# A change to a kernel

A Trainium2 kernel in raw Bass. Each change is traced through the code before it is run; then its result is given, and at the end why.

## The inputs

From the reference program:

~~~python
D_MODEL = 1024
BATCH = 1
SEQ = 1024
DEPTH = 1
DEC_BATCH = 8
DEC_SEQ = 8
PAST_LEN = 1024
PAGE_SIZE = 128
HEAD_DIM = 64
NSA_HEADS = 8
NSA_KV_HEADS = 2
NSA_GROUP = NSA_HEADS // NSA_KV_HEADS
NSA_W = NSA_HEADS * HEAD_DIM
NSA_KV_W = NSA_KV_HEADS * HEAD_DIM
CMP_LEN = 32
CMP_STRIDE = 16
CMP_HID = 128
SLC_BLOCK = 64
SLC_TOPK = 16
WINDOW = 512
RET_HEADS = 4
RET_W = RET_HEADS * HEAD_DIM
RET_CHUNK = 64
MEM_HEADS = 4
MEM_W = MEM_HEADS * HEAD_DIM
N_MEM = 256
MIX_W = NSA_W + RET_W + MEM_W
IN_SIZES = (NSA_W, 2 * NSA_KV_W, 2 * NSA_KV_W, 2 * NSA_KV_W, 3 * NSA_HEADS, NSA_W, RET_W, RET_W, RET_W, RET_W, MEM_W, MEM_W)
IN_W = 2 * NSA_W + 6 * NSA_KV_W + 3 * NSA_HEADS + 4 * RET_W + 2 * MEM_W
Q_BLOCK = 128
ROPE_BASE = 10000.0
EPS = 1e-6
NEG_INF = -1e30
SCALE = HEAD_DIM ** -0.5
kernel_name = 'hymba_nsa_retention_decoder_step'
_drawn_inputs = setup_inputs
def setup_inputs(seed: int = 0) -> dict:
    key = jax.random.key(seed)
    ks = jax.random.split(key, 24)
    f32 = jnp.float32
    nrm = lambda k, s, sc: jax.random.normal(k, s, f32) * sc
    n_pages = PAST_LEN // PAGE_SIZE
    n_used = DEC_BATCH * n_pages
    n_pool = n_used + n_used // 4
    wb = min(WINDOW, PAST_LEN)
    page_table = jax.random.permutation(ks[8], n_pool)[:n_used].reshape(DEC_BATCH, n_pages).astype(jnp.int32)
    return {
        'x_prompt': nrm(ks[0], (BATCH, SEQ, D_MODEL), 1.0),
        'mem_prompt': nrm(ks[1], (BATCH, N_MEM, D_MODEL), 1.0),
        'x_sample': nrm(ks[2], (DEC_BATCH, DEC_SEQ, D_MODEL), 1.0),
        'cache_nsa_cmp': nrm(ks[3], (DEPTH, n_pool, PAGE_SIZE, 2, NSA_KV_HEADS, HEAD_DIM), 1.0),
        'cache_nsa_slc': nrm(ks[4], (DEPTH, n_pool, PAGE_SIZE, 2, NSA_KV_HEADS, HEAD_DIM), 1.0),
        'cache_nsa_win': nrm(ks[5], (DEPTH, DEC_BATCH, wb, 2, NSA_KV_HEADS, HEAD_DIM), 1.0),
        'state_ret': nrm(ks[6], (DEPTH, DEC_BATCH, RET_HEADS, HEAD_DIM, HEAD_DIM), 1.0),
        'cache_mem': nrm(ks[7], (DEPTH, DEC_BATCH, N_MEM, 2, MEM_HEADS, HEAD_DIM), 1.0),
        'page_table': page_table,
        'ln_mix': 1.0 + nrm(ks[9], (DEPTH, D_MODEL), 0.05),
        'w_in': nrm(ks[10], (DEPTH, D_MODEL, IN_W), D_MODEL ** -0.5),
        'cmp_pe': nrm(ks[11], (DEPTH, 2, CMP_LEN, HEAD_DIM), 0.1),
        'cmp_w1': nrm(ks[12], (DEPTH, 2, CMP_LEN * HEAD_DIM, CMP_HID), (CMP_LEN * HEAD_DIM) ** -0.5),
        'cmp_b1': nrm(ks[13], (DEPTH, 2, CMP_HID), 0.02),
        'cmp_w2': nrm(ks[14], (DEPTH, 2, CMP_HID, HEAD_DIM), CMP_HID ** -0.5),
        'ret_gn': 1.0 + nrm(ks[15], (DEPTH, RET_W), 0.05),
        'ln_mem': 1.0 + nrm(ks[16], (DEPTH, D_MODEL), 0.05),
        'w_mem_kv': nrm(ks[17], (DEPTH, D_MODEL, 2 * MEM_W), D_MODEL ** -0.5),
        'w_out': nrm(ks[18], (DEPTH, MIX_W, D_MODEL), MIX_W ** -0.5),
        'ln_final': 1.0 + nrm(ks[19], (D_MODEL,), 0.05),
    }
def setup_inputs(seed=0):
    import zlib
    import numpy as np
    out = dict(_drawn_inputs(seed))
    spreads = {}
    factors = {'cache_nsa_cmp': 2.764,
     'cache_nsa_slc': 4.878,
     'cmp_pe': 5.637,
     'cmp_b1': 8.0,
     'ret_gn': 4.299,
     'cache_mem': 3.24}
    for name, (base, spread) in spreads.items():
        noise = np.random.default_rng([zlib.crc32(name.encode()), seed]).standard_normal(out[name].shape)
        drawn = base * np.exp(spread * noise) if base else spread * noise
        out[name] = jnp.asarray(drawn.astype(out[name].dtype))
    for name, factor in factors.items():
        out[name] = (out[name] * factor).astype(out[name].dtype)
    return out
~~~

## The kernel

This version passes the check below. Parts that the changes do not touch are left out, as marked.

~~~python
import numpy as np
import concourse.bass as bass
from concourse import mybir
F32 = mybir.dt.float32
F32R = mybir.dt.float32r
BF16 = mybir.dt.bfloat16
I32 = mybir.dt.int32
ALU = mybir.AluOpType
ACT = mybir.ActivationFunctionType
AX = mybir.AxisListType
D = 1024
T = 1024
NDB, DS = 8, 8
NS_TOK = NDB * DS
# ... lines 15 to 17 left out
QT = T // 128
NT = QT + 1
NM = 256
WIN = 512
INW = 3352
KT = D // 128
SCALE = HD ** -0.5
EPS = 1e-6
NEG = -1e30
C_QN, C_KVC, C_KVS, C_KVW, C_G, C_ZN, C_QR, C_ZR, C_QM, C_ZM = 0, 512, 768, 1024, 1280, 1304, 1816, 2584, 2840, 3096
CHUNKS = [(0, 512, 256), (0, 768, 256), (0, 1816, 256), (0, 2072, 256), (0, 2328, 256), (0, 1024, 280), (1, 0, 256), (0, 0, 256),
# ... lines 29 to 31 left out
def tile_rows(n):
    return NS_TOK if n == QT else 128
def tile_col(n):
    return 128 * n if n <= QT else T + NS_TOK + 128 * (n - NT)
# ... lines 36 to 76 left out
M_CAUSAL, M_TAIL, M_CMP, M_NEW, M_WINH = 0, 128, 256, 256 + 64 * QT, 256 + 64 * QT + 256
M_W = M_WINH + 8
class Region:
    def __init__(self, nc, at, tag):
        self.nc, self.at, self.tag = nc, at, tag
    def __call__(self, name, shape, dt=F32):
# ... lines 83 to 88 left out
        self.eng, self.sem, self.n = eng, sem, 0
    def do(self, ins):
        self.n += 1
        ins.then_inc(self.sem, 1)
    def wait(self):
        self.eng.wait_ge(self.sem, self.n)
    def step(self, ins):
        self.do(ins)
        self.wait()
def build(nc, io):
# ... lines 99 to 101 left out
    def S(name):
        if name not in sem:
            sem[name] = nc.alloc_semaphore(name)
        return sem[name]
    hD = nc.dram_tensor("h_scratch", [T + NS_TOK, INW], F32, kind="Internal").ap()
# ... lines 107 to 115 left out
    w_n = [n for _, _, n in CHUNKS]
# ... lines 117 to 124 stand in the diff
    colc = fix("colc", [128, 19])
    KCs = fix("KCs", [128, NDB, 64])
# ... lines 127 to 131 left out
    small = fix("small", [128, 160])
# ... lines 133 to 136 left out
    WMAX = 280
    HST = 4
    ra = Region(nc, arena, "a_")
# ... lines 140 to 145 stand in the diff
    xs = [ra(f"xs{i}", [128, D]) for i in range(2)]
    gb = ra("gb", [128, 2, D])
    x_end = ra.at
    psum = nc.alloc_psum_tensor("psum", [128, 8 * 512], F32)
# ... lines 150 to 194 left out
    NPT = 6
    rp = Region(nc, arena, "p_")
    split_at = rp.at
    QA = [rp(f"QA{i}", [128, 12, 128], F32R) for i in range(2)]
    qb1_at = rp.at
    rp.at += 12 * 128 * 4
    QB = [rp("QB0", [128, 12, 128], F32R), nc.alloc_sbuf_tensor_at("p_QB1", [128, 12, 128], F32R, offset=qb1_at)]
    assert rp.at <= split_at + 2 * (4 * 4 * WMAX) + 2 * (KT * 4 * WMAX) and qb1_at + 12 * 128 * 4 >= split_at + 2 * (4 * 4 * WMAX) + KT * 4 * WMAX
    P = [rp(f"P{i}", [128, T]) for i in range(2)]
    ssum = rp("ssum", [128, 2, 28])
    gw = rp("gw", [128, 2, 28])
    nb = rp("nb", [128, NNB])
# ... lines 207 to 212 stand in the diff
    qd1 = rp("qd1", [128, 12, 2, HD])
# ... lines 214 to 217 left out
    maskb = rp("maskb", [128, M_W], BF16)
# ... lines 219 to 233 left out
    SG = ru("SG", [128, 2, NPG, 256])
    MK = nc.alloc_sbuf_tensor_at("s_MK", [128, 4, 2, 512], F32, offset=sg_at)
    wg_at = ru.at
    WG = ru("WG", [128, 2, 4, 256])
    ru.at = wg_at + 4 * 2 * 512 * 4
# ... lines 239 to 246 left out
    PC = ru("PC", [128, 64])
    pw_at = ru.at
    PW = ru("PW", [128, WIN + 64])
# ... lines 250 to 266 left out
    sc = ru("sc", [128, 2, 14])
# ... lines 268 to 275 left out
    dwraw = [rd(f"wraw{i}", [128, 4, 512]) for i in range(2)]
    dwhi = [rd(f"whi{i}", [128, KT, 512], F32R) for i in range(2)]
    dwlo = [rd(f"wlo{i}", [128, KT, 512], F32R) for i in range(2)]
    gf = rd("gf", [128, D])
# ... lines 280 to 282 left out
    dxh = [rd(f"xh{i}", [128, KT, 128], F32R) for i in range(2)]
    dxl = [rd(f"xl{i}", [128, KT, 128], F32R) for i in range(2)]
    xr = [rd(f"xr{i}", [128, D]) for i in range(2)]
    assert rd.at <= split_at + 4 * 12 * 128 * 4
    rd = Region(nc, ks_at, "d_")
    yt = [rd(f"yt{i}", [128, D]) for i in range(2)]
    yo = [rd(f"yo{i}", [128, D]) for i in range(2)]
# ... lines 290 to 295 left out
    MEM_CHUNKS = (6, 8)
# ... lines 297 to 328 left out
        groups = [[("pe", 0)], [("split", ("c", 1))]]
# ... lines 330 to 361 left out
    proj_jobs, b_steps = trunk()
    ring = [e for what, e in b_steps if what == "split"]
    ring_at = {e: 2 * k for k, e in enumerate(ring)}
    def by_act(j):
        return j in ACT_CHUNKS
    def evac_count(q, act):
        return sum(by_act(j) == act for j, _ in proj_jobs[:q + 1])
    def wait_evac(eng, q):
        act = by_act(proj_jobs[q][0])
        eng.wait_ge(S("h_evac_act") if act else S("h_evac_dve"), evac_count(q, act))
# ... lines 372 to 381 left out
        (kind, j), half = ring[m // 2], m % 2
# ... lines 383 to 391 left out
        kind, j = e
# ... lines 393 to 396 left out
    def split_hi(act, e):
        for half in range(2):
# ... lines 399 to 404 left out
            raw, hi, _ = split_views(e, half)
            nc.scalar.copy(hi, raw).then_inc(S("w_hi"), 1)
    def split_lo(dve, e):
        for half in range(2):
# ... lines 409 to 417 stand in the diff
    def job_out(q):
        j, t = proj_jobs[q]
        return psum[0:tile_rows(t), 512 * (q % 4):512 * (q % 4) + w_n[j]]
# ... lines 421 to 427 stand in the diff
                sp.wait_ge(S("x_scaled"), n - 1)
            sp.dma_start(xraw[n % 2][0:tile_rows(n), :], x_rows[n]).then_inc(S(f"x_in{n % 2}"), 16)
        load_x(0)
        sp.dma_start(gb[:, 0, :], io["ln_mix"].to_broadcast([128, D])).then_inc(S("gain_in"), 16)
        load_raw(sp, 0)
# ... lines 433 to 444 stand in the diff
            elif what == "x_end":
                sp.wait_ge(S("x_scaled"), NT + 2)
# ... lines 447 to 502 left out
        rows = slice(128 * i, 128 * i + 128)
# ... lines 504 to 510 left out
    def pool_trunk(pool):
        ch = Link(pool, S("r_pool"))
        pool.wait_ge(S("x_scaled"), 3)
        pool.dma_start(pD[:, :, 0:1], io["page_table"].rearrange("b (p o q) -> (b p) o q", o=1, q=1).to_broadcast([NDB * NPG, NPG, 1]), allow_slow_non_contiguous=True).then_inc(S("row_in"), 16)
# ... lines 515 to 521 stand in the diff
        ch.step(pool.tensor_copy(rowi[1][:], rowf[:]))
        for what, n in b_steps:
# ... lines 524 to 589 left out
    def pe_trunk(pe):
        def project(q):
# ... lines 592 to 594 left out
            if j == 0 or (j in MEM_CHUNKS and q == first_job[j]):
                pe.wait_ge(S("x_lo"), 2 * (NT + 2 if j else t + 1))
# ... lines 597 to 603 stand in the diff
            r = irows(item(idx)[0])
# ... lines 605 to 646 left out
        for what, n in b_steps:
# ... lines 648 to 710 left out
        rows, other = slice(64 * kv, 64 * kv + 64), slice(64 - 64 * kv, 128 - 64 * kv)
        return KM[rows, kv::2, :], KM[other, kv::2, :], psum[rows, 2048:2560].rearrange("p (h m) -> p h m", h=2)
    def act_trunk(act):
# ... lines 714 to 717 left out
        for what, n in b_steps:
# ... lines 719 to 726 left out
            elif what == "x_end":
                hi(NT + 1)
            elif what == "split":
# ... lines 730 to 741 stand in the diff
# ... lines 742 to 789 left out
    def dve_trunk(dve):
        ch = Link(dve, S("x_dve"))
# ... lines 792 to 812 left out
        for what, n in b_steps:
            if what == "x":
# ... lines 815 to 818 left out
                ch.step(nc.vector.reciprocal(small[0:r, 48 + n:49 + n], small[0:r, 32 + n:33 + n]))
# ... lines 820 to 829 stand in the diff
                lo(n)
            elif what == "x_end":
# ... lines 832 to 837 stand in the diff
                if n >= HST:
                    dve.wait_ge(S(f"h_out{n % HST}"), 16 * (n // HST))
                nc.vector.tensor_copy(hst[n % HST][0:tile_rows(t), 0:w_n[j]], job_out(n)).then_inc(S("h_evac_dve"), 1)
# ... lines 841 to 1020 left out
    UN = 18
    SM = 28
    NG = 5
# ... lines 1024 to 1026 left out
    S_CHUNKS = [[(0, 128), (1, 128), (2, 128), (3, 128)], [(4, 128), (5, 128), (6, 128), (7, 128)],
                [(8, 128), (9, 128), (10, 128), (11, 128)], [(T_NEWS, 64), (T_NEWW, 64), (T_CMP, 64)]]
    D_ORDER = [QT] + list(range(QT))
    def numbers(g):
# ... lines 1031 to 1037 stand in the diff
        g, j = l // 4, l % 2
        h, k0 = g + 4 * j, 0 if l % 4 < 2 else max(0, i - WIN // 128)
        n = 128 * (i + 1 - k0)
        halves = [(base, n)] if n <= 512 else [(base, n // 2), (base + 512, n // 2)]
        if l % 4 < 2:
            return [(6 * g + j, 6 * g + j, 0, h, 0, n, halves, 0)]
        return [(6 * g + 2 + 2 * j, 6 * g + 2 + j, 1, h, k0, n, halves, 0), (6 * g + 3 + 2 * j, 6 * g + 4 + j, 2, h, 0, 64, [(base + 512 + 448, 64)], 640)]
    def tiles_of(v):
        return [(a, k, min(128, s[5])) for a, s in enumerate(softmaxes(v)) for k in range((s[5] + 127) // 128)]
    def sample_groups():
        groups = [[("t", ("sq",))]]
        for g in range(2):
# ... lines 1050 to 1064 stand in the diff
        act_of, turn, ranks = [], [0], {}
        def add(c):
            kind = c[0]
            copied = kind in ("p", "mk", "mt", "kt", "st")
            act_of.append(turn[0] % 2 == 0 if copied else kind == "sw")
            turn[0] += copied
            chunks.append(c)
            steps.append(("t", len(chunks) - 1))
# ... lines 1073 to 1084 left out
        def pv():
            pair = waiting.pop(0)
            steps.append(("pv", pair))
            v = chunks[pair[1]][1]
            a, k, _ = chunks[pair[1]][2][-1]
            if v % UN in (3, 7, 11, 15, 17) and a == 1 and 128 * (k + 1) >= softmaxes(v)[a][5]:
                n = NG * (v // UN) + (v % UN) // 4
                steps.append(("ot", n))
                outs.append([n, 0])
        groups = sample_groups()
        first = 4
# ... lines 1096 to 1098 left out
        for v in range(NV):
# ... lines 1100 to 1102 left out
            tiles = tiles_of(v)
# ... lines 1104 to 1116 stand in the diff
                steps.append(("load_z", i + 1))
            if i + 1 < QT and l in (9, 11, 13):
# ... lines 1119 to 1158 left out
        return sum(test(k) for k in range(c))
# ... lines 1160 to 1177 left out
    for what, n in p_steps:
# ... lines 1179 to 1184 left out
        at, n = s[6][0]
# ... lines 1186 to 1192 left out
    def wait_norm(eng, n):
# ... lines 1194 to 1199 stand in the diff
        def load_mem(g):
# ... lines 1201 to 1221 left out
        for what, n in p_steps:
# ... lines 1223 to 1237 left out
            elif what == "load_w":
# ... lines 1239 to 1245 stand in the diff
                if n == 0:
                    sp.wait_ge(S("p_tr"), q_last[QT - 1] + 1)
# ... lines 1248 to 1253 left out
            elif what == "load_x":
                t = D_ORDER[n]
# ... lines 1256 to 1265 stand in the diff
        if k < 12:
            return PW[:, 128 * (k - 8):128 * (k - 8) + w]
        return {T_NEWS: PSl[:, 1024:1088], T_NEWW: PW[:, 512:576], T_CMP: PC[:, 0:64]}[k]
# ... lines 1269 to 1302 stand in the diff
        def pair_scores(out, p, keys):
# ... lines 1304 to 1314 left out
                pe.wait_ge(S("p_exp"), sm_count(v) - len(sms) + 1 + tiles[-1][0])
# ... lines 1316 to 1417 left out
        def pv(pair):
            v = p_chunks[pair[0]][1]
            i, l = v // UN, v % UN
            if pair[0] == p_index[0]:
                pe.wait_ge(S("p_v"), 48)
            wait_chunks_read(pe, pair)
            if l >= 16:
                sides = [[(p, k, 128) for p, (a, k, _) in enumerate(p_chunks[pair[0]][2]) if a == j] for j in range(2)]
            else:
                sides = [[(p, k, w) for p, (_, k, w) in enumerate(p_chunks[pair[0]][2])]] * 2
            for m in range(len(sides[0])):
                for j in range(2):
                    p, k, w = sides[j][m]
                    vj = v if l >= 16 else v + j
                    a = j if l >= 16 else p_chunks[pair[j]][2][p][0]
                    _, num, b, h, k0, keys = softmaxes(vj)[a][0:6]
                    g = NG * i + num // 6
                    if j == 0 and k == 0 and num in (0, 6, 12, 18, 24) and g >= 1:
                        pe.wait_ge(S("p_ot"), g)
                    at = 512 * 7 + 128 * ((num - numbers(num // 6).start) // 2)
                    kv = HD * (h // 4)
                    val = VM[:, k, HD * h:HD * h + HD] if b == 3 else VC[0:w, NDB, kv:kv + HD] if b == 2 else V[:, b, k0 + k, kv:kv + HD]
                    i_mm = nc.tensor.matmul(psum[64 * j:64 * j + 64, at:at + 128], val, PTs[p_rank[pair[j]] % NPT][0:w, 128 * p:128 * p + 128],
# ... lines 1441 to 1461 stand in the diff
            elif what == "t":
# ... lines 1463 to 1467 left out
    def pt_copy(eng, copy, c, sem):
# ... lines 1469 to 1474 stand in the diff
    def sample_copy(eng, copy, c, sem):
        kind, src = p_chunks[c], bank(4 + c % 3)
# ... lines 1477 to 1486 left out
        else:
            part = S_CHUNKS[kind[2]]
            w, n = part[0][1], len(part)
            copy(PTS[0:w, part[0][0]:part[0][0] + n, :], src[0:w, 0:128 * n].rearrange("p (j c) -> p j c", j=n)).then_inc(sem, 1)
    def split_dst(c, lo):
# ... lines 1492 to 1498 stand in the diff
        return bank(4 + c % 3).rearrange("p (j c) -> p j c", j=4)[:, :, 0:r]
    kv_rows = lambda c: hD[0:T, c:c + 256]
    kv_new = lambda c: hD[T:T + NS_TOK, c:c + 256]
    kv_copies = [(io["new_cmp_p"][0, 0].rearrange("t a k d -> t (a k d)"), kv_rows(C_KVC)),
                 (io["new_slc_p"][0, 0].rearrange("t a k d -> t (a k d)"), kv_rows(C_KVS)),
                 (io["new_win_p"][0, 0].rearrange("t a k d -> t (a k d)"), kv_rows(C_KVW)[T - WIN:T]),
                 (io["new_cmp_s"][0].rearrange("b t a k d -> (b t) (a k d)"), kv_new(C_KVC)),
# ... lines 1506 to 1511 stand in the diff
            dst = (PC[:, 0:63], PW[:], PSl[:])[j]
            nc.scalar.activation(dst, dst, ACT.Exp, bias=snb[:, 4 + j:5 + j], scale=SCALE, accum_out=ssm[:, 4 + j:5 + j]).then_inc(S("s_exp"), 1)
        for what, n in p_steps:
# ... lines 1515 to 1528 left out
            elif what == "t":
                kind = p_chunks[n]
                if kind[0] in "qx":
                    act.wait_ge(S("p_tr"), n + 1)
                    if kind[0] == "q" and kind[1] >= 2:
                        act.wait_ge(S("p_qk"), UN * (kind[1] - 1))
# ... lines 1535 to 1541 stand in the diff
                        nc.scalar.copy(split_dst(n, False), split_src(n)).then_inc(S("p_shi"), 1)
# ... lines 1543 to 1566 left out
                sample_exp(n, 1)
# ... lines 1568 to 1594 stand in the diff
            for s in softmaxes(v):
                g = SM * i + s[0]
                if g >= NNB:
# ... lines 1598 to 1614 stand in the diff
                                    w.rearrange("p (u o) -> p u o", o=1).to_broadcast([128, n_g, HD]), ALU.mult).then_inc(S("pt_dve"), 1)
        def sample_top(j, of, count, sem):
# ... lines 1617 to 1619 left out
        def sample_chunk(c):
# ... lines 1621 to 1663 left out
            else:
# ... lines 1665 to 1673 left out
                nc.vector.scalar_tensor_tensor(out=t[:], in0=oh[:, :, 1], scalar=colc[:, 5:6], in1=t[:], op0=ALU.mult, op1=ALU.add).then_inc(S("pt_dve"), 1)
                wait_chunk_read(dve, c)
# ... lines 1676 to 1683 stand in the diff
                if kind in "qx":
# ... lines 1685 to 1690 left out
                elif not chunk_act(n):
# ... lines 1692 to 1697 left out
                    else:
# ... lines 1699 to 1704 stand in the diff
# ... lines 1705 to 1708 left out
            elif what == "ms":
                wait_chunk_read(dve, place["ss", n, 1])
# ... lines 1711 to 1735 stand in the diff
        ch.do(pool.tensor_tensor(zs[:, 512:768], OC[0:NS_TOK, QT], zs[:, 512:768], ALU.mult))
# ... lines 1737 to 1740 left out
    def pool_mix_tile(pool, ch, i):
        z = zt[i % 2]
        on = Oi[:, 0:24].rearrange("p (g b j) d -> p b g (j d)", b=3, j=2)
        ch.do(pool.tensor_tensor(z[:, 512:768], OC[:, i], z[:, 512:768], ALU.mult))
        ch.do(pool.tensor_tensor(z[:, 768:1024], Oi[:, 24:28].rearrange("p h d -> p (h d)"), z[:, 768:1024], ALU.mult))
        ch.step(pool.tensor_tensor(on[:, 0], on[:, 0], on[:, 1], ALU.add))
# ... lines 1747 to 1752 stand in the diff
        wait_stored(pool, len(proj_jobs) - 1)
        def load_z(i):
            rows = slice(128 * i, 128 * i + 128)
# ... lines 1756 to 1758 left out
            for o, c, n in ((0, C_ZN, 512), (512, C_ZR, 256), (768, C_ZM, 256)):
# ... lines 1760 to 1765 stand in the diff
# ... lines 1766 to 1768 left out
        for what, n in p_steps:
# ... lines 1770 to 1781 left out
            elif what == "norm" and n % NG == NG - 1:
# ... lines 1783 to 1787 left out
# ... lines 1788 to 1793 stand in the diff
                g = gs[:].rearrange("p (r h o) -> p h r o", r=3, o=1).to_broadcast([NS_TOK, 8, 3, HD])
                ch.step(pool.tensor_tensor(on_s[:], on_s[:], g, ALU.mult))
# ... lines 1796 to 1806 stand in the diff
# ... lines 1807 to 1836 left out
    arrays, io = {}, {}
# ... lines 1838 to 1840 left out
        io[name] = nc.dram_tensor(f"in_{name}", a.shape, mybir.dt.from_np(a.dtype), kind="ExternalInput").ap()
    for name, shape in _OUTS:
        io[name] = nc.dram_tensor(f"out_{name}", shape, F32, kind="ExternalOutput").ap()
# ... lines 1844 to 1846 left out
~~~

## The check

Each version is built for the chip and then run in the instruction-level simulator with its race detector on. The run must end, and the outputs must be finite and agree with the reference within bounds. A version can fail by a data race, a semaphore race, a deadlock, NaN or inf, wrong values, a read of memory that it has not written, or a refusal by the build. The simulator fills memory that was never written with NaN and refuses most reads of bytes that still belong to an earlier tile.

## Change 1, to the kernel above

~~~diff
--- before.py
+++ after.py
@@ -117,8 +117,8 @@
     new_mem = io["new_mem"][0, 0].rearrange("m a h d -> m (a h d)")
     fix = Region(nc, BASE, "f_")
     NCOL = T + NS_TOK + 2 * 128
-    xhi = fix("xhi", [128, KT, NCOL], F32R)
-    xlo = fix("xlo", [128, KT, NCOL], F32R)
+    xhi = fix("xhi", [128, KT, NCOL + NS_TOK], F32R)
+    xlo = fix("xlo", [128, KT, NCOL - NS_TOK], F32R)
     ident_at = fix.at
     ident = fix("ident", [128, 128])
     identb = fix("identb", [128, 128], BF16)
@@ -140,6 +140,7 @@
     wraw = [ra(f"wraw{i}", [128, 4 * WMAX]) for i in range(2)]
     whi = [ra(f"whi{i}", [128, KT, WMAX], F32R) for i in range(2)]
     wlo = [ra(f"wlo{i}", [128, KT, WMAX], F32R) for i in range(2)]
+    hst_at = ra.at
     hst = [ra(f"hst{i}", [128, WMAX]) for i in range(HST)]
     z_at = ra.at
     xraw = [ra(f"xraw{i}", [128, D]) for i in range(2)]
@@ -207,6 +208,7 @@
     rw = rp("rw", [128, 2, 8])
     zt = [rp(f"zt{i}", [128, D]) for i in range(2)]
     gt = [rp(f"gt{i}", [128, 24]) for i in range(2)]
+    pt_at = rp.at
     PTs = [rp(f"PT{i}", [128, 512]) for i in range(NPT - 1)]
     assert rp.at >= z_at, (rp.at, z_at)
     qd1_at = rp.at
@@ -409,9 +411,14 @@
             dve.wait_ge(S("w_hi"), ring_at[e] + half + 1)
             raw, hi, lo = split_views(e, half)
             nc.vector.tensor_tensor(lo, raw, hi.bitcast(F32), ALU.subtract).then_inc(S("w_split"), 1)
-    def mm3(out, jw, k, n, col, rows, first, last):
-        hi, lo = xhi[:, k, col:col + rows], xlo[:, k, col:col + rows]
+    def mm3(out, jw, k, n, t, first, last):
         wh, wl = whi[jw][:, k, 0:n], wlo[jw][:, k, 0:n]
+        if t == QT:
+            both = xhi[:, k, T:T + 2 * NS_TOK]
+            nc.tensor.matmul(out, both, wh, start=first, stop=False)
+            return nc.tensor.matmul(out, both, wl, start=False, stop=last)
+        ch, cl = tile_col(t) + (NS_TOK if t > QT else 0), tile_col(t) - (NS_TOK if t > QT else 0)
+        hi, lo = xhi[:, k, ch:ch + 128], xlo[:, k, cl:cl + 128]
         nc.tensor.matmul(out, hi, wh, start=first, stop=False)
         nc.tensor.matmul(out, hi, wl, start=False, stop=False)
         return nc.tensor.matmul(out, lo, wh, start=False, stop=last)
@@ -421,7 +428,8 @@
     def x_src(n, g):
         return bank(4 + (2 * n + g) % 4).rearrange("p (k c) -> p k c", k=4)[:, :, 0:tile_rows(n)]
     def x_split(n, g, dst):
-        return dst[:, 4 * g:4 * g + 4, tile_col(n):tile_col(n) + tile_rows(n)]
+        at = tile_col(n) + (NS_TOK if n > QT and dst is xhi or n == QT and dst is xlo else -NS_TOK if n > QT else 0)
+        return (xhi if n == QT else dst)[:, 4 * g:4 * g + 4, at:at + tile_rows(n)]
     def sp_trunk(sp):
         def load_x(n):
             if n >= 2:
@@ -433,12 +441,13 @@
         sp.dma_start(ident[:], io["c_ident"]).then_inc(S("ident_in"), 16)
         load_raw(sp, 1)
         load_x(1)
-        sp.dma_start(gb[:, 1, :], io["ln_mem"].to_broadcast([128, D])).then_inc(S("const_in"), 16)
         sp.dma_start(colc[:], io["c_col"]).then_inc(S("const_in"), 16)
         sp.dma_start(pt[:], io["page_table"].rearrange("b p -> (b p)").rearrange("(a n) -> a n", a=1)).then_inc(S("const_in"), 16)
         for what, n in b_steps:
             if what == "x" and n + 2 < NT + 2:
                 load_x(n + 2)
+                if n == 2:
+                    sp.dma_start(gb[:, 1, :], io["ln_mem"].to_broadcast([128, D])).then_inc(S("gain_m"), 16)
             elif what == "split" and n in (("w", 0), ("w", 1), ("c", 0), ("w", 2)) or what == "load_w":
                 load_raw(sp, ring_at[n] + 2)
                 load_raw(sp, ring_at[n] + 3)
@@ -515,7 +524,7 @@
         pool.wait_ge(S("row_in"), 16)
         pool.dma_start(rowi[0][:], pD[:, :, 0].rearrange("(u j) c -> (j c) u", u=NDB // 2), allow_slow_non_contiguous=True).then_inc(S("row_in"), 16)
         pool.wait_ge(S("row_in"), 32)
-        pool.wait_ge(S("const_in"), 48)
+        pool.wait_ge(S("const_in"), 32)
         ch.step(pool.tensor_copy(rowf[:], rowi[0][:]))
         ch.step(pool.tensor_scalar(rowf[:], rowf[:], float(NPG), None, ALU.mult))
         ch.step(pool.tensor_tensor(rowf[:], rowf[:], colc[:, 18:19].to_broadcast([128, NDB // 2]), ALU.add))
@@ -597,7 +606,7 @@
             if q >= 4:
                 wait_evac(pe, q - 4)
             for k in range(KT):
-                l = mm3(job_out(q), j % 2, k, w_n[j], tile_col(t), tile_rows(t), k == 0, k == KT - 1)
+                l = mm3(psum[:, 512 * (q % 4):512 * (q % 4) + w_n[j]], j % 2, k, w_n[j], t, k == 0, k == KT - 1)
             l.then_inc(S("h_mm"), 1)
         def regions(c):
             idx, g = c // 4, c % 4
@@ -730,12 +739,17 @@
                 split_hi(act, n)
             elif what == "ev" and by_act(proj_jobs[n][0]):
                 j, t = proj_jobs[n]
-                act.wait_ge(S("h_mm"), n + 1)
-                if n >= HST:
-                    act.wait_ge(S(f"h_out{n % HST}"), 16 * (n // HST))
                 src, dst = job_out(n), hst[n % HST][0:tile_rows(t)]
+                if t == QT:
+                    act.wait_ge(S("h_fold"), sum(by_act(k) and u == QT for k, u in proj_jobs[:n + 1]))
+                    src = dst[:, 0:w_n[j]]
+                else:
+                    act.wait_ge(S("h_mm"), n + 1)
+                    if n >= HST:
+                        act.wait_ge(S(f"h_out{n % HST}"), 16 * (n // HST))
                 if j == 5:
-                    nc.scalar.copy(dst[:, 0:256], src[:, 0:256]).then_inc(S("h_part"), 1)
+                    if t != QT:
+                        nc.scalar.copy(dst[:, 0:256], src[:, 0:256]).then_inc(S("h_part"), 1)
                     nc.scalar.activation(dst[:, 256:280], src[:, 256:280], ACT.Sigmoid).then_inc(S("h_evac_act"), 1)
                 else:
                     nc.scalar.activation(dst[:, 0:256], src, ACT.Silu).then_inc(S("h_evac_act"), 1)
@@ -820,10 +834,12 @@
                 rsqrt_polish(dve, ch, small[0:r, 48 + n:49 + n], small[0:r, 16 + n:17 + n], small[0:r, 64 + n:65 + n])
                 if n >= 2:
                     dve.wait_ge(S("x_tr"), 2 * (n - 1))
+                if n == NT:
+                    dve.wait_ge(S("gain_m"), 16)
                 nc.vector.scalar_tensor_tensor(out=xs[n % 2][0:r, :], in0=xraw[n % 2][0:r, :], scalar=small[0:r, 48 + n:49 + n],
                                                in1=gb[0:r, int(n >= NT), :], op0=ALU.mult, op1=ALU.mult).then_inc(S("x_scaled"), 1)
                 if n == 1:
-                    dve.wait_ge(S("const_in"), 48)
+                    dve.wait_ge(S("const_in"), 32)
                     dve.wait_ge(S("ident_in"), 16)
                     nc.vector.tensor_copy(identb[:], ident[:]).then_inc(S("identb"), 1)
             elif what == "hl":
@@ -832,6 +848,14 @@
                 lo(NT + 1)
             elif what == "split":
                 split_lo(dve, n)
+            elif what == "ev" and proj_jobs[n][1] == QT:
+                j = proj_jobs[n][0]
+                dve.wait_ge(S("h_mm"), n + 1)
+                if n >= HST:
+                    dve.wait_ge(S(f"h_out{n % HST}"), 16 * (n // HST))
+                dst, at = hst[n % HST][0:NS_TOK, 0:w_n[j]], 512 * (n % 4)
+                ch.step(nc.vector.tensor_copy(dst, psum[NS_TOK:2 * NS_TOK, at:at + w_n[j]]))
+                nc.vector.tensor_tensor(dst, dst, job_out(n), ALU.add).then_inc(S("h_fold") if by_act(j) else S("h_evac_dve"), 1)
             elif what == "ev" and not by_act(proj_jobs[n][0]):
                 j, t = proj_jobs[n]
                 dve.wait_ge(S("h_mm"), n + 1)
@@ -1031,7 +1055,7 @@
         return slice(6 * g, min(6 * g + 6, SM))
     def softmaxes(v):
         i, l = v // UN, v % UN
-        base = 1024 * (v % 2)
+        base = 1024 * ((v + 1) % 2)
         if l >= 16:
             m = l - 16
             return [(24 + 2 * m + j, 24 + 2 * m + j, 3, 2 * m + j, 0, NM, [(base + 512 * j, NM)], 256 * j) for j in range(2)]
@@ -1050,15 +1074,15 @@
             groups += [[("t", ("mk", b))] for b in range(4 * g, 4 * g + 4)]
             groups += [[("t", ("mq", g))], [("me", g)], [("t", ("mt", g))], [], [("t", ("mv", g)), *([("load_pair", 0)] if g == 1 else [])], [("store_mem", g)]]
         for p in range(NPAIR):
-            groups += [[("t", ("sc", p))], [("ec", p)], [("nc", p)], [], [("t", ("si", p))]]
+            groups += [[("t", ("sc", p))], [("ec", p)], [("nc", p)], [], [("t", ("si", p))]] + ([[], []] if p == 0 else [])
             groups += [[("t", ("kt", p, c))] for c in (4, 5)]
             groups += [[("t", ("sw", p))], [("mw", p), ("t", ("kt", p, 0))], [("ew", p), ("t", ("kt", p, 2))], [("t", ("ss", p, 0))],
-                       [("t", ("kt", p, 1))], [("t", ("kt", p, 3))], [("t", ("st", p, 2))], [("t", ("ss", p, 1))], [("ms", p)], [("es", p)],
+                       [("t", ("kt", p, 1))], [("t", ("kt", p, 3))], [("t", ("ss", p, 1))], [("ms", p)], [("es", p)], [("t", ("st", p, 2))],
                        [("t", ("st", p, 3))], [("t", ("st", p, 0))], [("t", ("st", p, 1))], [("t", ("sv", p))] + ([("load_pair", p + 1)] if p + 1 < NPAIR else []),
                        [("store_pair", p)]]
         groups += [[("load_fin", 0)], [], [("fin", 0)], [], [], [("load_w", 0)], [("load_w", 1)], [], []]
         for m in range(4):
-            groups += [[("w_hi", m)], [("w_lo", m)] + ([("load_w", m + 2)] if m < 2 else []), []]
+            groups += [[("w_hi", 2 * m)], [("w_lo", 2 * m), ("w_hi", 2 * m + 1)], [("w_lo", 2 * m + 1)] + ([("load_w", m + 2)] if m < 2 else [])]
         return groups
     def schedule():
         chunks, steps, waiting, outs = [], [], [], []
@@ -1104,13 +1128,13 @@
             mine = []
             for f in range(0, len(tiles), 4):
                 mine.append(add_p(v, tiles[f:f + 4]))
-                if waiting and ranks[waiting[0][1]] + 2 <= ranks[mine[-1]]:
-                    pv()
                 if l >= 16:
                     waiting.append((mine[-1], mine[-1]))
                 elif l % 2:
                     waiting.append((partner[len(mine) - 1], mine[-1]))
             partner = mine
+            while waiting and (l % 2 == 0 or l >= 16) and waiting[0][1] not in mine:
+                pv()
             if v + 2 < NV:
                 steps.append(("sm", v + 2))
             if i >= 1 and i + 1 < QT and l == 5:
@@ -1194,6 +1218,12 @@
         eng.wait_ge(S("pt_dve"), chunks_final_dve(place["o", n]))
     def mix_done(t):
         return (S("s_mxo"), 16) if t == QT else (S(f"p_mxo{t % 2}"), 16 * (t // 2 + 1))
+    def y_half(of, n, jj):
+        return of[n % 2][0:tile_rows(D_ORDER[n]), 512 * jj:512 * jj + 512]
+    def y_out(n, jj):
+        t = D_ORDER[n]
+        dst = io["y_prompt"][0, 128 * t:128 * t + 128, :] if t < QT else io["y_sample"].rearrange("b s d -> (b s) d")
+        return dst[:, 512 * jj:512 * jj + 512]
     def sp_attend(sp):
         wait_stored(sp, len(proj_jobs) - 1)
         srows = hD[T:T + NS_TOK, :]
@@ -1239,7 +1269,7 @@
                 if n == 0:
                     sp.wait_ge(S("s_mxo"), 16)
                 if n >= 2:
-                    sp.wait_ge(S("dw_split"), n - 1)
+                    sp.wait_ge(S("dw_split"), 2 * (n - 1))
                 sp.dma_start(dwraw[n % 2][:], wo_src[n // 2][:, 4 * (n % 2):4 * (n % 2) + 4, :]).then_inc(S(f"dw_in{n % 2}"), 16)
             elif what == "load_m":
                 t = D_ORDER[n]
@@ -1256,10 +1286,13 @@
                 if n == 0:
                     sp.wait_ge(S("p_qk"), NV)
                 if n >= 2:
-                    sp.wait_ge(S("d_sum"), n - 1)
+                    sp.wait_ge(S("d_sum"), 2 * (n - 1))
                 sp.dma_start(xr[n % 2][0:tile_rows(t)], x_rows[t]).then_inc(S(f"d_x{n % 2}"), 16)
+            elif what == "y":
+                sp.wait_ge(S("d_y"), 2 * n + 1)
+                sp.dma_start(y_out(n, 0), y_half(yo, n, 0)).then_inc(S(f"y_out{n % 2}"), 16)
         for i in range(2):
-            sp.wait_ge(S(f"y_out{i}"), 16 * len(range(i, NT, 2)))
+            sp.wait_ge(S(f"y_out{i}"), 32 * len(range(i, NT, 2)))
     def s_prob(k, w):
         if k < 8:
             return PSl[:, 128 * k:128 * k + w]
@@ -1269,34 +1302,42 @@
     def pe_attend(pe):
         pe.wait_ge(S("p_klo"), 10)
         pe.wait_ge(S("p_maskb"), 1)
-        wait_evac(pe, max(q for q, (j, _) in enumerate(proj_jobs) if by_act(j)))
         wait_evac(pe, max(q for q, (j, _) in enumerate(proj_jobs) if not by_act(j)))
+        last = len(proj_jobs) - 1
+        assert last % 4 == 0 and all(by_act(j) for j, _ in proj_jobs[last - 3:])
         def qk(v):
             i = v // UN
+            if v < 2:
+                wait_evac(pe, last - 1 + v)
             if v == 0:
                 pe.wait_ge(S("q0_lo"), 3)
             elif v % UN == 0:
                 pe.wait_ge(S("pt_dve"), chunks_final_dve(q_last[i]))
             if v >= 2:
                 pe.wait_ge(S("p_exp"), sm_count(v - 2))
-            for s in softmaxes(v):
-                _, _, b, h, k0, n, views, _ = s
+            masked = set()
+            for _, _, b, h, k0, n, views, _ in softmaxes(v):
                 for a, (at, w) in enumerate(views):
+                    if b == 2:
+                        om, m_at = psum[:, at:at + w], M_CMP + 64 * i
+                    elif b == 1 and i >= WIN // 128 and a == 0:
+                        om, m_at = psum[:, at:at + 128], M_TAIL
+                    elif b < 2 and a == len(views) - 1:
+                        om, m_at = psum[:, at + w - 128:at + w], M_CAUSAL
+                    else:
+                        continue
+                    fresh = at // 512 not in masked
+                    masked.add(at // 512)
+                    nc.tensor.matmul(om, identb[:], maskb[:, m_at:m_at + om.shape[1]], start=fresh, stop=False, skip_group_check=True)
+            for _, _, b, h, k0, n, views, _ in softmaxes(v):
+                for at, w in views:
+                    a = (at - views[0][0]) // 512
                     o = psum[:, at:at + w]
                     keys = slice(128 * k0 + w * a, 128 * k0 + w * a + w)
                     k = KM[:, h, keys] if b == 3 else KCp[:, h // 4, :] if b == 2 else KS[:, b, h // 4, keys]
-                    masks = []
-                    if b == 2:
-                        masks.append((o, M_CMP + 64 * i))
-                    if b == 1 and i >= WIN // 128 and a == 0:
-                        masks.append((o[:, 0:128], M_TAIL))
-                    if b < 2 and a == len(views) - 1:
-                        masks.append((o[:, w - 128:w], M_CAUSAL))
                     hq = h if b < 3 else 8 + h
-                    nc.tensor.matmul(o, QA[i % 2][:, hq, :], k, start=True, stop=False)
-                    l = nc.tensor.matmul(o, QB[i % 2][:, hq, :], k, start=False, stop=not masks)
-                    for n_m, (om, m_at) in enumerate(masks):
-                        l = nc.tensor.matmul(om, identb[:], maskb[:, m_at:m_at + om.shape[1]], start=False, stop=n_m == len(masks) - 1)
+                    nc.tensor.matmul(o, QA[i % 2][:, hq, :], k, start=at // 512 not in masked, stop=False, skip_group_check=True)
+                    l = nc.tensor.matmul(o, QB[i % 2][:, hq, :], k, start=False, stop=True, skip_group_check=True)
             l.then_inc(S("p_qk"), 1)
         def mask_add(out, m_at):
             return nc.tensor.matmul(out, identb[:], maskb[:, m_at:m_at + out.shape[1]], start=False, stop=True, skip_group_check=True)
@@ -1441,21 +1482,24 @@
                                             start=k == 0, stop=128 * (k + 1) >= keys, skip_group_check=True)
             i_mm.then_inc(S("p_pv"), 1)
         def project(d):
-            r = tile_rows(D_ORDER[d])
             pe.wait_ge(S("pt_dve"), chunks_final_dve(x_last[d]))
             if d == 0:
-                pe.wait_ge(S("dw_split"), 4)
+                pe.wait_ge(S("dw_split"), 8)
                 pe.wait_ge(S("p_exp"), SM * QT)
             if d >= 2:
-                pe.wait_ge(S("d_sum"), d - 1)
+                pe.wait_ge(S("d_sum"), 2 * (d - 1))
             for jj in range(2):
-                o = psum[0:r, 1024 * (d % 2) + 512 * jj:1024 * (d % 2) + 512 * jj + 512]
+                o = psum[:, 1024 * (d % 2) + 512 * jj:1024 * (d % 2) + 512 * jj + 512]
                 for k in range(KT):
-                    hi, lo = dxh[d % 2][:, k, 0:r], dxl[d % 2][:, k, 0:r]
+                    if D_ORDER[d] == QT:
+                        nc.tensor.matmul(o, dxh[d % 2][:, k, :], dwhi[jj][:, k], start=k == 0, stop=False)
+                        l = nc.tensor.matmul(o, dxh[d % 2][:, k, :], dwlo[jj][:, k], start=False, stop=k == KT - 1)
+                        continue
+                    hi, lo = dxh[d % 2][:, k], dxl[d % 2][:, k]
                     nc.tensor.matmul(o, hi, dwhi[jj][:, k], start=k == 0, stop=False)
                     nc.tensor.matmul(o, hi, dwlo[jj][:, k], start=False, stop=False)
                     l = nc.tensor.matmul(o, lo, dwhi[jj][:, k], start=False, stop=k == KT - 1)
-            l.then_inc(S("d_mm"), 1)
+                l.then_inc(S("d_mm"), 1)
         for what, n in p_steps:
             if what == "qk":
                 qk(n)
@@ -1469,6 +1513,10 @@
         n, w = len(p_chunks[c][2]), max(t[2] for t in p_chunks[c][2])
         r = p_rank[c]
         eng.wait_ge(S("p_tr"), c + 1)
+        if r < NPT - 1:
+            for b in range(HST):
+                if hst_at + 4 * WMAX * b < pt_at + 2048 * (r + 1) and pt_at + 2048 * r < hst_at + 4 * WMAX * (b + 1):
+                    eng.wait_ge(S(f"h_out{b}"), 16 * len(range(b, len(proj_jobs), HST)))
         if r >= NPT:
             eng.wait_ge(S("p_pv"), pv_freed[p_index[r - NPT]])
         copy(PTs[r % NPT][0:w, 0:128 * n], bank(4 + c % 3)[0:w, 0:128 * n]).then_inc(sem, 1)
@@ -1492,7 +1540,9 @@
         kind, i, part = p_chunks[c]
         if kind == "q":
             return (QB if lo else QA)[i % 2][:, 4 * part:4 * part + 4, :]
-        return (dxl if lo else dxh)[i % 2][:, 4 * part:4 * part + 4, 0:tile_rows(D_ORDER[i])]
+        if D_ORDER[i] == QT:
+            return dxh[i % 2][:, 4 * part:4 * part + 4, NS_TOK * lo:NS_TOK * lo + NS_TOK]
+        return (dxl if lo else dxh)[i % 2][:, 4 * part:4 * part + 4, :]
     def split_src(c):
         kind, i, part = p_chunks[c]
         r = 128 if kind == "q" else tile_rows(D_ORDER[i])
@@ -1506,6 +1556,7 @@
                  (io["new_slc_s"][0].rearrange("b t a k d -> (b t) (a k d)"), kv_new(C_KVS)),
                  (io["new_win_s"][0, :, WIN - DS:WIN].rearrange("b t a k d -> b t (a k d)"), kv_new(C_KVW).rearrange("(b t) n -> b t n", b=NDB))]
     def act_attend(act):
+        nc.scalar.activation(small[:, 152:153], ident[:, 0:1], ACT.Exp).then_inc(S("p_table"), 1)
         act.wait_ge(S("h_mm"), len(proj_jobs))
         def sample_exp(p, j):
             act.wait_ge(S("s_nb"), 3 * p + j + 1)
@@ -1535,7 +1586,7 @@
                     if kind[0] == "x" and kind[1] < 2:
                         act.wait_ge(S("p_qk"), NV)
                     if kind[0] == "x" and kind[1] >= 2:
-                        act.wait_ge(S("d_mm"), kind[1] - 1)
+                        act.wait_ge(S("d_mm"), 2 * (kind[1] - 1))
                     if kind[0] == "q":
                         nc.scalar.activation(split_dst(n, False), split_src(n), ACT.Copy, scale=SCALE).then_inc(S("p_shi"), 1)
                     else:
@@ -1568,27 +1619,23 @@
             elif what == "es":
                 sample_exp(n, 2)
             elif what == "w_hi":
-                act.wait_ge(S(f"dw_in{n % 2}"), 16 * (n // 2 + 1))
-                nc.scalar.copy(dwhi[n // 2][:, 4 * (n % 2):4 * (n % 2) + 4], dwraw[n % 2][:]).then_inc(S("dw_hi"), 1)
+                m, ks = n // 2, slice(2 * (n % 4), 2 * (n % 4) + 2)
+                act.wait_ge(S(f"dw_in{m % 2}"), 16 * (m // 2 + 1))
+                nc.scalar.copy(dwhi[m // 2][:, ks], dwraw[m % 2][:, 2 * (n % 2):2 * (n % 2) + 2]).then_inc(S("dw_hi"), 1)
             elif what == "y":
                 r = tile_rows(D_ORDER[n])
-                act.wait_ge(S("d_sum"), n + 1)
-                if n >= 2:
-                    act.wait_ge(S(f"y_out{n % 2}"), 16 * (n // 2))
-                nc.scalar.activation(yo[n % 2][0:r], yt[n % 2][0:r], ACT.Square, accum_out=small[0:r, n:n + 1]).then_inc(S("d_ss"), 1)
+                for jj in range(2):
+                    act.wait_ge(S("d_sum"), 2 * n + jj + 1)
+                    if jj == 0 and n >= 2:
+                        act.wait_ge(S(f"y_out{n % 2}"), 32 * (n // 2))
+                    nc.scalar.activation(y_half(yo, n, jj), y_half(yt, n, jj), ACT.Square, accum_out=small[0:r, n + 80 * jj:n + 80 * jj + 1]).then_inc(S("d_ss"), 1)
                 act.wait_ge(S("d_ms"), n + 1)
                 nc.scalar.activation(small[0:r, 32 + n:33 + n], small[0:r, 16 + n:17 + n], ACT.Sqrt).then_inc(S("d_sd"), 1)
+                act.wait_ge(S("d_y"), 2 * n + 2)
+                act.dma_start(y_out(n, 1), y_half(yo, n, 1)).then_inc(S(f"y_out{n % 2}"), 16)
     def dve_attend(dve):
         ch = Link(dve, S("p_dve"))
         dve.wait_ge(S("h_mm"), len(proj_jobs))
-        ch.step(nc.vector.memset(gw[:, :, 24:28], 1.0))
-        def gates(i):
-            dve.wait_ge(S(f"p_g{i % 2}"), 16 * (i // 2 + 1))
-            g = gt[i % 2][:].rearrange("p (b j g) -> p g b j", b=3, j=2)
-            w = gw[:, i % 2, 0:24].rearrange("p (g b j) -> p g b j", b=3, j=2)
-            for b in range(3):
-                ch.do(nc.vector.tensor_copy(w[:, :, b], g[:, :, (b + 1) % 3]))
-            ch.wait()
         def maxima(v):
             i = v // UN
             dve.wait_ge(S("p_qk"), v + 1)
@@ -1598,17 +1645,22 @@
                     dve.wait_ge(S("p_exp"), g - NNB + 1)
                 nc.vector.tensor_reduce(out=nb[:, g % NNB:g % NNB + 1], in_=s_view(s), op=ALU.max, axis=AX.X if len(s[6]) == 1 else AX.XY,
                                         negate=True).then_inc(S("p_nb"), 1)
+        def weights(n):
+            i, us = n // NG, numbers(n % NG)
+            w = rw[:, n % 2, 0:us.stop - us.start]
+            dve.wait_ge(S("p_exp"), SM * i + us.stop)
+            if n >= 2:
+                wait_norm(dve, n - 2)
+            ch.step(nc.vector.reciprocal(w, ssum[:, i % 2, us]))
+            dve.wait_ge(S("p_gw"), i + 1)
+            nc.vector.scalar_tensor_tensor(out=w, in0=w, scalar=1e30, in1=gw[:, i % 2, us], op0=ALU.min, op1=ALU.mult).then_inc(S("p_rw"), 1)
         def normalize(c):
             n = p_chunks[c][1]
             i, us = n // NG, numbers(n % NG)
             n_g = us.stop - us.start
             w = rw[:, n % 2, 0:n_g]
-            if n >= 2:
-                wait_norm(dve, n - 2)
             dve.wait_ge(S("p_tr"), c + 1)
-            ch.step(nc.vector.tensor_scalar(w, ssum[:, i % 2, us], 1e-30, None, ALU.max))
-            ch.step(nc.vector.reciprocal(w, w))
-            ch.step(nc.vector.tensor_tensor(w, w, gw[:, i % 2, us], ALU.mult))
+            dve.wait_ge(S("p_rw"), n + 1)
             if n % NG == 0 and i >= 1:
                 dve.wait_ge(S("p_mix"), i)
             nc.vector.tensor_tensor(Oi[:, us, :], bank(4 + c % 3, n_g * HD).rearrange("p (u d) -> p u d", d=HD),
@@ -1676,8 +1728,6 @@
                 nc.vector.tensor_tensor(t[:], t[:], rs3[:].rearrange("p (r o) -> p r o", o=1).to_broadcast([128, 3, HD]), ALU.mult).then_inc(S("s_o"), 1)
         for what, n in p_steps:
             if what == "sm":
-                if n % UN == 0:
-                    gates(n // UN)
                 maxima(n)
             elif what == "t":
                 kind = p_chunks[n][0]
@@ -1699,6 +1749,8 @@
                         if kind == "sq":
                             dve.wait_ge(S("s_zero"), 6)
                         sample_chunk(n)
+            elif what == "ot":
+                weights(n)
             elif what == "nc":
                 dve.wait_ge(S("s_exp"), 3 * n + 1)
                 ch.step(nc.vector.reciprocal(ssm[:, 8:9], ssm[:, 4:5]))
@@ -1711,25 +1763,34 @@
                 sample_top(6, PSl[:], 3 * n + 3, "s_nb")
             elif what == "w_lo":
                 dve.wait_ge(S("dw_hi"), n + 1)
-                ks = slice(4 * (n % 2), 4 * (n % 2) + 4)
-                nc.vector.tensor_tensor(dwlo[n // 2][:, ks], dwraw[n % 2][:], dwhi[n // 2][:, ks].bitcast(F32), ALU.subtract).then_inc(S("dw_split"), 1)
+                m, ks = n // 2, slice(2 * (n % 4), 2 * (n % 4) + 2)
+                nc.vector.tensor_tensor(dwlo[m // 2][:, ks], dwraw[m % 2][:, 2 * (n % 2):2 * (n % 2) + 2], dwhi[m // 2][:, ks].bitcast(F32), ALU.subtract).then_inc(S("dw_split"), 1)
             elif what == "y":
                 r = tile_rows(D_ORDER[n])
                 if n == 0:
                     dve.wait_ge(S("d_const"), 16)
-                dve.wait_ge(S("d_mm"), n + 1)
-                dve.wait_ge(S(f"d_x{n % 2}"), 16 * (n // 2 + 1))
-                o = 1024 * (n % 2)
-                nc.vector.tensor_tensor(yt[n % 2][0:r], psum[0:r, o:o + 1024], xr[n % 2][0:r], ALU.add).then_inc(S("d_sum"), 1)
-                dve.wait_ge(S("d_ss"), n + 1)
-                v = small[0:r, 16 + n:17 + n]
-                nc.vector.tensor_scalar(v, small[0:r, n:n + 1], 1.0 / D, EPS, ALU.mult, ALU.add).then_inc(S("d_ms"), 1)
+                v, v0 = small[0:r, 16 + n:17 + n], small[0:r, 96 + n:97 + n]
+                for jj in range(2):
+                    dve.wait_ge(S("d_mm"), 2 * n + jj + 1)
+                    if jj == 0:
+                        dve.wait_ge(S(f"d_x{n % 2}"), 16 * (n // 2 + 1))
+                    o = 1024 * (n % 2) + 512 * jj
+                    x = y_half(xr, n, jj)
+                    if D_ORDER[n] == QT:
+                        ch.step(nc.vector.tensor_tensor(x, psum[r:2 * r, o:o + 512], x, ALU.add))
+                    nc.vector.tensor_tensor(y_half(yt, n, jj), psum[0:r, o:o + 512], x, ALU.add).then_inc(S("d_sum"), 1)
+                dve.wait_ge(S("d_ss"), 2 * n + 1)
+                ch.step(nc.vector.tensor_scalar(v0, small[0:r, n:n + 1], 1.0 / D, EPS, ALU.mult, ALU.add))
+                dve.wait_ge(S("d_ss"), 2 * n + 2)
+                nc.vector.scalar_tensor_tensor(out=v, in0=small[0:r, 80 + n:81 + n], scalar=1.0 / D, in1=v0, op0=ALU.mult, op1=ALU.add).then_inc(S("d_ms"), 1)
                 dve.wait_ge(S("d_sd"), n + 1)
                 y = small[0:r, 48 + n:49 + n]
                 ch.step(nc.vector.reciprocal(y, small[0:r, 32 + n:33 + n]))
                 rsqrt_polish(dve, ch, y, v, small[0:r, 64 + n:65 + n])
-                nc.vector.scalar_tensor_tensor(out=yo[n % 2][0:r], in0=yt[n % 2][0:r], scalar=y, in1=gf[0:r], op0=ALU.mult, op1=ALU.mult).then_inc(S("d_y"), 1)
-                dve.wait_ge(S("d_y"), n + 1)
+                for jj in range(2):
+                    nc.vector.scalar_tensor_tensor(out=y_half(yo, n, jj), in0=y_half(yt, n, jj), scalar=y, in1=gf[0:r, 512 * jj:512 * jj + 512],
+                                                   op0=ALU.mult, op1=ALU.mult).then_inc(S("d_y"), 1)
+                dve.wait_ge(S("d_y"), 2 * n + 2)
     def pool_mix_sample(pool, ch):
         z = zs[:, 0:512].rearrange("p (h d) -> p h d", d=HD)
         zm = zs[:, 768:1024].rearrange("p (h d) -> p h d", d=HD)
@@ -1747,6 +1808,15 @@
         ch.step(pool.tensor_tensor(on[:, 0], on[:, 0], on[:, 2], ALU.add))
         zn = z[:, 0:512].rearrange("p (j g d) -> p g j d", j=2, g=4)
         pool.tensor_tensor(zn, on[:, 0].rearrange("p g (j d) -> p g j d", j=2), zn, ALU.mult).then_inc(S("p_mix"), 1)
+    def pool_gates(pool, i):
+        pool.wait_ge(S(f"p_g{i % 2}"), 16 * (i // 2 + 1))
+        if i >= 2:
+            wait_norm(pool, NG * (i - 1) - 1)
+        g = gt[i % 2][:].rearrange("p (b j g) -> p g b j", b=3, j=2)
+        w = gw[:, i % 2, 0:24].rearrange("p (g b j) -> p g b j", b=3, j=2)
+        for b in range(3):
+            k = pool.tensor_copy(w[:, :, b], g[:, :, (b + 1) % 3])
+        k.then_inc(S("p_gw"), 1)
     def pool_attend(pool):
         ch = Link(pool, S("p_pool"))
         pool.wait_ge(S("h_mm"), len(proj_jobs))
@@ -1760,6 +1830,9 @@
                 pool.dma_start(zt[i % 2][:, o:o + n], hD[rows, c:c + n]).then_inc(S(f"p_z{i % 2}"), 16)
         load_z(0)
         load_z(1)
+        ch.step(pool.memset(gw[:, :, 24:28], 1.0))
+        pool_gates(pool, 0)
+        pool_gates(pool, 1)
         pool.memset(QP[:], 0.0).then_inc(S("s_zero"), 1)
         pool.memset(QM[:], 0.0).then_inc(S("s_zero"), 1)
         pool.memset(pp[:], 0.0).then_inc(S("s_zero"), 1)
@@ -1788,6 +1861,7 @@
                 pool.dma_start(mD[128 * i:128 * i + 128, :], zt[i % 2][:]).then_inc(S(f"p_mxo{i % 2}"), 16)
             elif what == "load_z":
                 load_z(n)
+                pool_gates(pool, n)
             elif what == "fin":
                 pool.wait_ge(S("on_in"), 16 * 2 * NDB)
                 pool.wait_ge(S("s_z"), 64)
@@ -1796,11 +1870,6 @@
                 pool_mix_sample(pool, ch)
                 pool.wait_ge(S("s_mix"), 1)
                 pool.dma_start(mD[T:T + NS_TOK, :], zs[:]).then_inc(S("s_mxo"), 16)
-            elif what == "y":
-                t = D_ORDER[n]
-                pool.wait_ge(S("d_y"), n + 1)
-                dst = io["y_prompt"][0, 128 * t:128 * t + 128, :] if t < QT else io["y_sample"].rearrange("b s d -> (b s) d")
-                pool.dma_start(dst, yo[n % 2][0:tile_rows(t)]).then_inc(S(f"y_out{n % 2}"), 16)
     with nc.Block() as block:
         @block.sync
         def _(sp):
~~~

### Trace

1. Hunks in order.
- `xhi` grows and `xlo` shrinks by 64 columns.
- `hst_at` and `pt_at` are recorded.
- `mm3` and `x_split` put tile QT's lo part beside its hi part.
- The `ln_mem` DMA moves to semaphore `gain_m`; `const_in` waits become 32.
- QT jobs write 128 PSUM rows; DVE folds them and signals `h_fold`.
- The softmax `base` parity flips; the sample groups, `pv` emission and weight splits are reordered.
- `y` is halved: `d_sum`, `d_mm`, `d_ss`, `d_y` double, and the output DMAs move to SP and ACT.
- `qk` issues masks first; PE's start wait for the ACT jobs moves into `qk`.
- `pt_copy` waits on `h_out`.
- ACT gains an Exp into `small` column 152.
- `weights` on DVE takes over part of `normalize`, and `pool_gates` on Pool replaces `gates`.

2. Column layout. `NCOL` is 1024+64+256 = 1344, so `xhi` has 1408 columns and `xlo` 1280. QT=8: hi at 1024..1087, lo at 1088..1151, both in `xhi`. Tile 9 has `tile_col` 1088: hi at 1152, lo at 1024. Tile 10: hi 1280..1407, lo 1152..1279. Both end exactly at the bound. `mm3` uses the same offsets (`ch`, `cl`), and `both` spans 1024..1151. No overlap.

3. Does the fold give the right sum and order? Rows 0..63 hold hi·(wh+wl), rows 64..127 lo·(wh+wl). DVE copies `psum[64:128]` to `dst`, waits through `ch.step`, then adds `job_out(n)`; each instruction has one PSUM input. For an ACT chunk it increments `h_fold`, ACT waits for the running count of such jobs, works in place and increments `h_evac_act`; otherwise `h_evac_dve` rises once, as `evac_count` expects. Bank reuse waits on `wait_evac(pe, q - 4)`, which follows the fold, and `hst` reuse is held by DVE's `h_out` wait. Both engines follow `b_steps`, so DVE reaches job n without needing ACT's job n.

4. `h_part` now loses the QT increment. Does a wait count it? No printed line waits on it, and any such line is left out. The fold's wait protects the in-place data itself.

5. Constants. Two DMAs remain on `const_in`: 32 is the full count. `gb[:, 1]` is first read at n = NT = 9, behind `gain_m` 16; SP issues it at the x step n=2. Ordered.

6. PE now starts earlier; can `qk` overwrite a bank still being evacuated? There are 13 input chunks over 9 tiles and 2 memory chunks over 2 tiles: 121 jobs, last = 120, bank 0. Jobs 118 and 119 are in banks 2 and 3, and 117 in bank 1. v=0 uses base 1024, banks 2 and 3, and waits for job 119; v=1 uses banks 0 and 1 and waits for 120. ACT's counts are in order, and the assertion requires the last four to be ACT jobs. DVE jobs are waited for at entry.

7. The removed wait also held back PT writes over `hst`. `hst_at` is 44800 bytes past `split_at`, running to 49280, inside the PT range. The new loop tests byte overlap for ranks 0..4 and waits for each overlapping buffer's final `h_out` total. Slot 5 lies elsewhere. Closed for both copying engines.

8. Mask-first accumulation. Take i=4, l=2, base B: window halves of 320 columns and cmp at B+960. The tail mask starts bank B; the causal mask starts the next bank at its columns 192..319; the cmp mask, not fresh, overwrites columns 448..511 on clear bits. QA with start=False then overwrites columns 0..191 and adds elsewhere. The Trainium skill's PSUM page says such a matmul adds where the bit is set and overwrites where it is clear, per quadrant and column. For b=0 with i=7 the first half is unmasked and its QA starts that bank; only one view lives there. Memory heads have no masks and start each bank. A fully masked row is left with its mask values as before.

9. PT slots. A pair holds up to four chunks, r..r+3; the next even unit adds r+4 and r+5, then both waiting pairs are popped. r+6 needs slot r, already freed by that pop; r+4 needs r-2, popped after r+1. Six slots suffice. At l=16, 17 and the next 0 one unit follows another. No cycle.

10. `weights(n)` at "ot": it waits for `p_exp` to reach SM*i+us.stop, and `rw[n % 2]` is protected by `wait_norm` of n-2. Is that a wait on DVE's own future? From ot 3 (l=16) to ot 5 (next l=4) several chunks pass; the lines that place "o" chunks are left out, but emission of the pops is no later than before. `normalize` waits for `p_rw`. Does 1/ssum become inf? `maxima` subtracts the row maximum, so a term exp(0) is expected.

11. `pool_gates`. Gates 0 and 1 follow the waited memset; gate i ≥ 2 waits for tile i-2's last norm. Only the third copy increments `p_gw`: each Q7 core finishes its share of one instruction before the next, per the Trainium skill's GPSIMD page, and the copies do not read each other. Reloading `gt` comes after the mix of tile i-2, which depends on `p_gw`. At l=5 the norm steps of the previous tile precede, as ot lands at l=0.

12. Weight splits: n=0..3 fill `dwhi[0]` in k pairs, 4..7 `dwhi[1]`. `load_w` 2 waits for 2, `load_w` 3 for 4, and PE for 8. Moving `st` 2 after `es` leaves its PW source written at `ew`, and the order of the sample's copied kinds unchanged.

13. Output tail. d=0 is QT: `dxh[0]` columns 0..63 hi, 64..127 lo; DVE adds rows 64..127 into `xr`, waits, then adds rows 0..63. Halves sit in separate banks, so PE and DVE do not collide. d=2 waits `d_sum` 2; ACT's x waits `d_mm` 2. `y_out` rises 32 per tile and both DMAs of tile n follow the Square that waited for 32*(n//2), so no other increment can meet that wait. `small` columns 0..8, 80..88 and 96..104 are disjoint from those printed.

14. The early Exp reads `ident`, loaded long before the transposes that ACT already waited on. Nothing printed waits on `p_table`.

15. Weighing: unseen waiters on `h_part` and `const_in` could hang, but no printed line shows one. The riskiest new access is PT over `hst`, closed by the `h_out` loop; the second is `qk` in banks 0 to 3, closed by `wait_evac(pe, last - 1 + v)`. A pass is the forecast.

Verdict before the run: it passes the check (chance of passing: 77 in 100).

### Result

The version passed the check. It also gave the right result on a Trainium2 chip.

## Why change 1 passed

A near version failed with a data race:

~~~text
RaceCondition: Single-core race (core 0)
WRITE(p_PT2_130) without proper synchronization with prior op READ(a_hst1_70) that updates h_out1 to 480, but this WRITE only waited on h_out1 >= 464. The prior op is SDMA packets on SWDGE queue 0 (qPoolDynamic) engines 0,1,2,3,4,5,6,7,8,9,10,11,12,13,14,15 (#123 on engine 0).
Prior Instruction I-15097 :  PL DMACopy wait:S[h_evac_act]>=42 out=[dt.float32@h_scratch_set+2148376:[[3352, 128], [1, 256]]] in=[dt.float32@a_hst1_70_set:[[280, 128], [1, 256]]] queue=qPoolDynamic mode=Copy oob_is_err=True cce_op=AluOpType.bypass single_packet=False ant_dge_precooked=False  update:S[h_out1]+=16
[cut]
~~~

From that version to this one:

~~~diff
--- before.py
+++ after.py
@@ -141,4 +141,5 @@
     whi = [ra(f"whi{i}", [128, KT, WMAX], F32R) for i in range(2)]
     wlo = [ra(f"wlo{i}", [128, KT, WMAX], F32R) for i in range(2)]
+    hst_at = ra.at
     hst = [ra(f"hst{i}", [128, WMAX]) for i in range(HST)]
     z_at = ra.at
@@ -208,4 +209,5 @@
     zt = [rp(f"zt{i}", [128, D]) for i in range(2)]
     gt = [rp(f"gt{i}", [128, 24]) for i in range(2)]
+    pt_at = rp.at
     PTs = [rp(f"PT{i}", [128, 512]) for i in range(NPT - 1)]
     assert rp.at >= z_at, (rp.at, z_at)
@@ -1512,4 +1514,8 @@
         r = p_rank[c]
         eng.wait_ge(S("p_tr"), c + 1)
+        if r < NPT - 1:
+            for b in range(HST):
+                if hst_at + 4 * WMAX * b < pt_at + 2048 * (r + 1) and pt_at + 2048 * r < hst_at + 4 * WMAX * (b + 1):
+                    eng.wait_ge(S(f"h_out{b}"), 16 * len(range(b, len(proj_jobs), HST)))
         if r >= NPT:
             eng.wait_ge(S("p_pv"), pv_freed[p_index[r - NPT]])
~~~

The change is easiest to break where `PTs` share arena bytes with `hst`. The `hst` buffers occupy bytes 44800 to 49279 of the arena. The five arena `PTs` start above byte 41664 (by the size of `nb`), and `assert rp.at >= z_at` puts their end at or past byte 49280, so they overlap that range.

An evacuation into `hst` orders only the earlier store of that buffer. Of the 121 jobs, job 117 is the last in buffer 1, and its evacuation waits for 16 × (117 // 4) = 464. Its own store then raises `h_out1` to 480.

The near version's message states exactly this gap: the `p_PT2` write waited on `h_out1 >= 464` while the Pool-queue DMA still read `a_hst1`. The two versions differ only in the lines that save `hst_at` and `pt_at`, test byte overlap and wait for `16 * len(range(b, len(proj_jobs), HST))`. For b = 1 that is 16 × 30 = 480.

The kernel before had no such wait. Its likely protection was DVE's `gates(0)`, which waited on `p_g0` before the first `maxima`; this change moves that wait to Pool. The load behind `p_g0` is not printed.

The deciding rule is from the code and the message: an engine's write over a DMA's source must wait for that DMA's own completion count, unless it is already ordered after that DMA's completion in another way. The Trainium skill's DMA page agrees that the full increment is the completion signal.

The trace in hindsight. The forecast was right. Step 7 decided it, through the overlap loop and the final `h_out` totals.

Step 7 has one false premise: "The removed wait also held back PT writes over `hst`". The wait removed in step 6 was on evacuations, and evacuating job 117 implies only `h_out1` 464, not the store that reaches 480. `qk` also still waits for jobs 119 and 120. The wait that likely held it was `gates` on `p_g0`.

Step 10's "emission of the pops is no later than before" is also false where units have two chunks. The old test popped the first waiting pair after the next even unit's first chunk, and the new loop pops it after the second. The pair that emits `ot` is no later, so the step's conclusion stands.

The other recounted numbers hold: 121 jobs, 44800 and 49280, six slots.

Steps 4 and 14 rested on left-out lines, as did step 7's place for slot 5 and step 10's `o` chunk order. The pass settles for the simulator the doubts about `h_part` and `const_in` waiters.

To carry over. When a wait moves to another engine, find which buffer reuse it also ordered, and check that each engine's write over a DMA's source waits for the last DMA's own completion count or is ordered after that DMA's completion in another way, since the evacuation that filled the buffer proves only the store before it.
